# A change to a kernel

A Trainium2 kernel in Tile. Each change is traced through the code before it is run; then its result is given, and at the end why.

## The inputs

From the reference program:

~~~python
D_MODEL = 1024
BATCH = 1
SEQ = 1024
DEPTH = 1
DEC_BATCH = 8
DEC_SEQ = 4
PAST_LEN = 2048
PAGE_SIZE = 128
HEAD_DIM = 64
N_HEADS = D_MODEL // HEAD_DIM
N_CHUNK_HEADS = N_HEADS // 2
N_ATTN_HEADS = N_HEADS - N_CHUNK_HEADS
N_KV_HEADS = 2
Q_PER_KV = N_ATTN_HEADS // N_KV_HEADS
CHUNK_WIDTH = N_CHUNK_HEADS * HEAD_DIM
ATTN_WIDTH = N_ATTN_HEADS * HEAD_DIM
KV_WIDTH = N_KV_HEADS * HEAD_DIM
IN_WIDTH = 2 * CHUNK_WIDTH + ATTN_WIDTH + 2 * KV_WIDTH
SPLITS = (CHUNK_WIDTH, 2 * CHUNK_WIDTH, 2 * CHUNK_WIDTH + ATTN_WIDTH, 2 * CHUNK_WIDTH + ATTN_WIDTH + KV_WIDTH)
CHUNK = 128
WINDOW = 128
D_FF = 4 * D_MODEL
EPS = 1e-6
ATTN_SCALE = HEAD_DIM ** -0.5
kernel_name = 'hymba_chunkmlp_swa_sink_step'
_drawn_inputs = setup_inputs
def setup_inputs(seed: int = 0) -> dict:
    key = jax.random.key(seed)
    ks = jax.random.split(key, 20)
    f32 = jnp.float32
    win = min(WINDOW, PAST_LEN)
    nrm = lambda k, shape: jax.random.normal(k, shape, f32)
    return {
        'x_prompt': nrm(ks[0], (BATCH, SEQ, D_MODEL)),
        'x_sample': nrm(ks[1], (DEC_BATCH, DEC_SEQ, D_MODEL)),
        'cache_win_k': nrm(ks[2], (DEPTH, DEC_BATCH, win, N_KV_HEADS, HEAD_DIM)),
        'cache_win_v': nrm(ks[3], (DEPTH, DEC_BATCH, win, N_KV_HEADS, HEAD_DIM)),
        'w_in': nrm(ks[4], (DEPTH, D_MODEL, IN_WIDTH)) * D_MODEL ** -0.5,
        'g_pre_mix': 1.0 + 0.05 * nrm(ks[5], (DEPTH, D_MODEL)),
        'ln_v_g': 1.0 + 0.05 * nrm(ks[6], (DEPTH, CHUNK_WIDTH)),
        'ln_v_b': 0.02 * nrm(ks[7], (DEPTH, CHUNK_WIDTH)),
        'w_spatial': nrm(ks[8], (DEPTH, N_CHUNK_HEADS, CHUNK, CHUNK)) * 0.5 * CHUNK ** -0.5,
        'b_spatial': 1.0 + 0.1 * nrm(ks[9], (DEPTH, N_CHUNK_HEADS, CHUNK)),
        'attn_sinks': 0.5 * nrm(ks[10], (DEPTH, N_KV_HEADS, Q_PER_KV)),
        'g_out_chunk': 1.0 + 0.05 * nrm(ks[11], (DEPTH, CHUNK_WIDTH)),
        'g_out_attn': 1.0 + 0.05 * nrm(ks[12], (DEPTH, ATTN_WIDTH)),
        'w_o': nrm(ks[13], (DEPTH, CHUNK_WIDTH + ATTN_WIDTH, D_MODEL)) * (CHUNK_WIDTH + ATTN_WIDTH) ** -0.5,
        'g_post_mix': 1.0 + 0.05 * nrm(ks[14], (DEPTH, D_MODEL)),
        'g_pre_ffn': 1.0 + 0.05 * nrm(ks[15], (DEPTH, D_MODEL)),
        'w_up': nrm(ks[16], (DEPTH, D_MODEL, D_FF)) * D_MODEL ** -0.5,
        'w_down': nrm(ks[17], (DEPTH, D_FF, D_MODEL)) * D_FF ** -0.5,
        'g_post_ffn': 1.0 + 0.05 * nrm(ks[18], (DEPTH, D_MODEL)),
    }
def setup_inputs(seed=0):
    import zlib
    import numpy as np
    out = dict(_drawn_inputs(seed))
    spreads = {}
    factors = {'ln_v_b': 2.851}
    for name, (base, spread) in spreads.items():
        noise = np.random.default_rng([zlib.crc32(name.encode()), seed]).standard_normal(out[name].shape)
        drawn = base * np.exp(spread * noise) if base else spread * noise
        out[name] = __import__('jax').numpy.asarray(drawn.astype(out[name].dtype))
    for name, factor in factors.items():
        out[name] = (out[name] * factor).astype(out[name].dtype)
    return out
~~~

## The kernel

This version passes the check below. Parts that the changes do not touch are left out, as marked.

~~~python
from contextlib import ExitStack
import concourse.bass as bass
import concourse.tile as tile
from concourse import mybir
from concourse.masks import make_identity
from concourse._compat import with_exitstack
F32 = mybir.dt.float32
F32R = mybir.dt.float32r
BF16 = mybir.dt.bfloat16
AF = mybir.ActivationFunctionType
ALU = mybir.AluOpType
PSUM = bass.MemoryType.PSUM
DRAM = bass.MemoryType.DRAM
P = 128
D = 1024
KT = D // P
NCH = 8
S = NCH * P
NB = 8
L = 4
NS = NB * L
T = S + NS
HD = 64
NQ = 4
DFF = 4096
NFT = DFF // P
FB = 4
NFB = NFT // FB
EPS = 1e-6
GC = 0.7978845608028654
GA = 0.044715
TB = [(0, NS + 3 * P), (NS + 3 * P, 3 * P), (NS + 6 * P, 2 * P)]
TBT = [(NCH, 0, 1, 2), (3, 4, 5), (6, 7)]
GB = 4
@with_exitstack
def hymba_step(ctx: ExitStack, tc: tile.TileContext, a: dict):
    nc = tc.nc
    vec, act, pool, pe = nc.vector, nc.scalar, nc.gpsimd, nc.tensor
    def load(out, in_):
        tc.keep_in_program_order(nc.sync.dma_start(out=out, in_=in_))
    deferred = []
    def store(out, in_):
        deferred.append((out, in_))
    def flush():
        for out, in_ in deferred:
            tc.keep_in_program_order(nc.scalar.dma_start(out=out, in_=in_))
        deferred.clear()
    def mm(out, lhsT, rhs, start, stop):
        tc.keep_in_program_order(pe.matmul(out, lhsT, rhs, start=start, stop=stop))
    def transpose(out, in_, n):
        tc.keep_in_program_order(pe.transpose(out, in_, ident[:n, :n]))
    const = ctx.enter_context(tc.tile_pool(name="const", bufs=1))
    small = ctx.enter_context(tc.tile_pool(name="small", bufs=3))
    hpool = ctx.enter_context(tc.tile_pool(name="hpool", bufs=1))
    wpool = ctx.enter_context(tc.tile_pool(name="wpool", bufs=16))
    stage = ctx.enter_context(tc.tile_pool(name="stage", bufs=3))
    psum = ctx.enter_context(tc.tile_pool(name="psum", bufs=4, space=PSUM))
    dpool = ctx.enter_context(tc.tile_pool(name="dpool", bufs=1, space=DRAM))
    ident = const.tile([P, P], F32, name="ident")
    make_identity(nc, ident)
    neghalf = const.tile([P, GB], F32, name="neghalf")
    vec.memset(neghalf, -0.5)
    g_mix = const.tile([P, KT], F32, name="g_mix")
    g_out = const.tile([P, KT], F32, name="g_out")
    rstd1 = const.tile([P, NCH + 1], F32, name="rstd1")
    hT_hi = hpool.tile([P, KT, T], F32R, name="hT_hi")
    hT_lo = hpool.tile([P, KT, T], F32R, name="hT_lo")
    pcm = ExitStack()
    spool = pcm.enter_context(tc.tile_pool(name="spool", bufs=1))
    sT = spool.tile([P, KT, 2 * NS], F32R, name="sT")
    merged_d = dpool.tile([T, D], F32, name="merged_d")
    x2_d = dpool.tile([T, D], F32, name="x2_d")
    kv_d = dpool.tile([NS, 2 * P], F32, name="kv_d")
    order = [NCH] + list(range(NCH))
    def rows(t):
        return NS if t == NCH else P
    def cols(t):
        return slice(0, NS) if t == NCH else slice(NS + t * P, NS + (t + 1) * P)
    def prow(t):
# ... lines 80 to 89 stand in the diff
    def rms_scale(out, ssq, width, eps):
        ms = small.tile([P, GB], F32, name="ms")
        r, n = ssq.shape
        vec.tensor_scalar(ms[:r, :n], ssq, 1.0 / width, eps, ALU.mult, ALU.add)
        pool.tensor_tensor(out, ms[:r, :n], neghalf[:r, :n], ALU.pow)
    def rms_scale2(out, ms2):
        ms = small.tile([P, GB], F32, name="ms")
        r = ms2.shape[0]
        vec.scalar_tensor_tensor(ms[:r, 0:1], ms2[:, 0:1], EPS, ms2[:, 1:2], ALU.add, ALU.add)
        pool.tensor_tensor(out, ms[:r, 0:1], neghalf[:r, 0:1], ALU.pow)
    def raw_load(src, shape):
        raw = stage.tile([P, D], F32, name="raw")
        v = raw if len(shape) == 2 else raw.rearrange("p (a b) -> p a b", a=shape[1])
        v = v if len(shape) > 2 else v[:, :shape[1]]
        load(v, src)
        return v
    def unit():
        return wpool.tile([P, 2, 512], F32R, name="w")
    def zbank():
        return psum.tile([P, 512], F32, name="z")
    def tbank():
        return psum.tile([P, 512], F32, name="t")
    TERMS = ((0, 0), (0, 1), (1, 0))
    def gemm3(pss, lhs, rhs):
        n = len(lhs)
        for k in range(n):
            for i, (p, q) in enumerate(TERMS):
                for ps, rk in zip(pss, rhs[k]):
                    mm(ps, lhs[k][p], rk[q], k == 0 and i == 0, k == n - 1 and i == 2)
                yield
    def gemm2(pss, lhs, rhs):
        n = len(lhs)
        for k in range(n):
            for i in range(2):
                for ps, rk in zip(pss, rhs[k]):
                    mm(ps, lhs[k], rk[i], k == 0 and i == 0, k == n - 1 and i == 1)
                yield
    def gemm_x(t, pss, rhs):
        if t == NCH:
            return gemm2([ps[:2 * NS] for ps in pss], [sT[:, k] for k in range(KT)], rhs)
        c = cols(t)
        return gemm3(pss, [(hT_hi[:, k, c], hT_lo[:, k, c]) for k in range(KT)], rhs)
    def fold(t, ps):
        if t != NCH:
            return ps
        f = stage.tile([P, D], F32, name="raw")
        n = ps.shape[1]
        act.copy(f[:NS, 512:512 + n], ps[NS:2 * NS])
        vec.tensor_tensor(f[:NS, :n], ps[:NS], f[:NS, 512:512 + n], ALU.add)
        return f[:, :n]
    def run(g, n=None):
        if n is None:
            for _ in g:
                pass
        else:
            for _ in range(n):
                if next(g, g) is g:
                    return
    def chain(*gs):
        for g in gs:
            yield from g
    def hl(tile_, *idx):
# ... lines 152 to 164 stand in the diff
            load(xT[:, :, :r], a["xT_sample"] if t == NCH else a["xT_prompt"][t])
# ... lines 166 to 178 stand in the diff
            vec.tensor_scalar(rs8[:r], rs, -HD ** -0.5, None, ALU.mult)
            return rs, rs8
        wq, wkv = [], []
        def load_qkv():
            for k in range(KT):
                if k % 2 == 0:
                    raw = raw_load(a["w_qkv"][k * P:(k + 1) * P, :], [P, 768])
                else:
                    raw = sp.tile([P, NK], F32, name="sc", bufs=2)[:, 0:768]
                    load(raw, a["w_qkv"][k * P:(k + 1) * P, :])
                gain = g_mix[:, k:k + 1]
                w = unit()
                split(w[:, 0], w[:, 1], raw[:, 0:512], gain)
                wq.append(w)
                if k % 2 == 0:
                    w = unit()
                ws = slice((k % 2) * 256, (k % 2) * 256 + 256)
                w = w if k % 2 == 0 else wkv_t[-1]
                if k % 2 == 0:
                    wkv_t.append(w)
                split(w[:, 0, ws], w[:, 1, ws], raw[:, 512:768], gain)
                wkv.append((w[:, 0, ws], w[:, 1, ws]))
        wkv_t = []
        class Proj:
# ... lines 203 to 208 stand in the diff
                yield from gemm_x(self.t, [self.zq, self.zk], [[hl(wq[k]), wkv[k]] for k in range(KT)])
# ... lines 210 to 215 stand in the diff
                self.kvn = qp.tile([P, 256], F32, name="kvn")
# ... lines 217 to 222 stand in the diff
                    transpose(tq[:, j * r:(j + 1) * r], self.qn[:r, j, :], r)
                transpose(tk[:, 0:r], self.kvn[:r, 0:P], r)
                self.qT = qp.tile([P, 2, NQ * P], F32R, name="qT")
                split(self.qT[:, 0, 0:NQ * r], self.qT[:, 1, 0:NQ * r], tq[:, 0:NQ * r])
                if t < NCH:
                    split(kT_hi[:, prow(t)], kT_lo[:, prow(t)], tk[:, 0:P])
                else:
                    split(cT_hi[:, NB * P:NK], cT_lo[:, NB * P:NK], tk[:, 0:NS])
                v = self.kvn[:r, P:2 * P]
                if t < NCH:
                    self.v = qp.tile([P, 2, 2, HD], F32R, name="v", bufs=4)
                    split(self.v[:, :, 0], self.v[:, :, 1], v.rearrange("p (k d) -> p k d", k=2))
                    if t == NCH - 1:
# ... lines 236 to 242 stand in the diff
            junk = qp.tile([P, 512], BF16, name="junk", bufs=1)
            ssq = small.tile([P, 1], F32, name="ssqb")
            act.activation(junk[:r], on[:r], AF.Square, accum_out=ssq[:r])
            rb = small.tile([P, 1], F32, name="rb")
            rms_scale(rb[:r], ssq[:r], 512, EPS)
            vec.tensor_scalar(on[:r], on[:r], rb[:r], None, ALU.mult)
            store(merged_d[cols(t), 512:1024], on[:r])
        def inverse_sum(nsink, nm, lsum, n):
            e = small.tile([P, 8], F32, name="esink")
            vec.tensor_tensor(e[:, :n], nm, nsink, ALU.subtract)
            act.activation(e[:, :n], e[:, :n], AF.Exp)
            rz = small.tile([P, 8], F32, name="rz")
# ... lines 255 to 260 stand in the diff
            NK = NB * P + NS
            slope_s = sp.tile([P, 2], F32, name="slope_s")
            nsink_s = sp.tile([P, 2], F32, name="nsink_s")
            prepare(NCH)
            load_qkv()
            cur = Proj(NCH)
            prepare(0)
            cur.scales = stats(NCH)
            load(slope_s, a["slope_sample"])
            load(nsink_s, a["sink_sample"])
            load(nsink_b, a["sinks_b"])
            pool.tensor_scalar(nsink_s, nsink_s, -1.0, 0.0, ALU.mult, ALU.add)
            pool.tensor_scalar(nsink_b, nsink_b, -1.0, 0.0, ALU.mult, ALU.add)
# ... lines 274 to 283 stand in the diff
            kraw = raw_load(a["kT_cache"], [P, NB * P])
            split(cT_hi[:, 0:NB * P], cT_lo[:, 0:NB * P], kraw)
# ... lines 286 to 299 stand in the diff
            scs = [sp.tile([P, NK], F32, name="sc", bufs=2) for _ in range(2)]
            nms = [small.tile([P, 4], F32, name="m_s") for _ in range(2)]
            cuts = [(0, 512), (512, 512), (NB * P, NS)]
            for i, (c0, n) in enumerate(cuts):
                ps = [tbank() for _ in range(2)]
                gs = []
                for kv in range(2):
                    rr = slice(kv * HD, (kv + 1) * HD)
                    gs.append(gemm3([ps[kv][:, 0:n]], [(cur.qT[rr, 0, 0:qn], cur.qT[rr, 1, 0:qn])],
                                    [[(cT_hi[rr, c0:c0 + n], cT_lo[rr, c0:c0 + n])]]))
                for _ in TERMS:
                    for g in gs:
                        next(g)
                for kv in range(2):
                    vec.scalar_tensor_tensor(scs[kv][:, c0:c0 + n], dist_s[:, c0:c0 + n], slope_s[:, kv:kv + 1],
                                             ps[kv][:, 0:n], ALU.mult, ALU.add)
                    vec.tensor_reduce(nms[kv][:, i:i + 1], scs[kv][:, c0:c0 + n], mybir.AxisListType.X, ALU.min)
            run(bg, 26)
            lsums, rzs = [], []
            for kv in range(2):
                vec.tensor_copy(nms[kv][:, 3:4], nsink_s[:, kv:kv + 1])
                nm = small.tile([P, 1], F32, name="nm_s")
                vec.tensor_reduce(nm, nms[kv], mybir.AxisListType.X, ALU.min)
                lsum = small.tile([P, 1], F32, name="l_s")
                act.activation(scs[kv], scs[kv], AF.Exp, scale=-1.0, bias=nm, accum_out=lsum)
                rz = inverse_sum(nsink_s[:, kv:kv + 1], nm, lsum, 1)
                vec.tensor_scalar(scs[kv], scs[kv], rz[:, 0:1], None, ALU.mult)
            for kv in range(2):
                rr = slice(kv * HD, (kv + 1) * HD)
                pT = sp.tile([P, 2, (NB + 1) * P], F32R, name="pT")
                for b0 in range(0, NB + 1, 4):
                    nb = min(4, NB + 1 - b0)
                    kk = NS if b0 == NB else P
                    tp = tbank()
                    for b in range(b0, b0 + nb):
                        transpose(tp[:kk, (b - b0) * P:(b - b0 + 1) * P], scs[kv][:, b * P:b * P + kk], P)
                    bb = slice(b0 * P, (b0 + nb) * P)
                    split(pT[:kk, 0, bb], pT[:kk, 1, bb], tp[:kk, 0:nb * P])
# ... lines 338 to 354 stand in the diff
                    transpose(tp[:NS, j * P:(j + 1) * P], oT[:, j, :], P)
                on = qp.tile([P, 512], F32, name="on")
                vec.tensor_copy(on[:NS], tp[:NS])
                store_b(NCH, on)
            run(bg, 2)
            tail()
            tail = None
            flush()
# ... lines 363 to 401 stand in the diff
                nm = small.tile([P, 8], F32, name="m")
                lsum = small.tile([P, 8], F32, name="lsum")
                scs, lhs, rhs = [], [[], []], [[], []]
                for kv in range(2):
                    scs.append(cp.tile([P, NQ, 2 * P], F32, name="sc", bufs=3))
                for jj in range(2):
                    ps = [tbank().rearrange("p (j c) -> p j c", j=2) for _ in range(2)]
                    for j2 in range(2):
                        js = slice((2 * jj + j2) * P, (2 * jj + j2 + 1) * P)
                        gs = []
                        for kv in range(2):
                            rr = slice(kv * HD, (kv + 1) * HD)
                            gs.append(gemm3([ps[kv][:, j2, 0:nk]], [(cur.qT[rr, 0, js], cur.qT[rr, 1, js])],
                                            [[(kT_hi[rr, k0:k0 + nk], kT_lo[rr, k0:k0 + nk])]]))
                        for _ in TERMS:
                            for g in gs:
                                next(g)
                    for kv in range(2):
                        for j2 in range(2):
                            j = 2 * jj + j2
                            h = kv * NQ + j
                            vec.tensor_tensor_reduce(
                                scs[kv][:, j, 0:nk], ps[kv][:, j2, 0:nk], bias[:, h, 2 * P - nk:2 * P], 1.0,
# ... lines 425 to 434 stand in the diff
                        tp = tbank()
                        for j in range(NQ):
                            transpose(tp[:, j * P:(j + 1) * P], scs[kv][:, j, blk * P:(blk + 1) * P], P)
                        pT = cp.tile([P, 2, 512], F32R, name="pT", bufs=3)
                        split(pT[:, 0, :], pT[:, 1, :], tp)
# ... lines 440 to 462 stand in the diff
                        transpose(tp[:, j * P:(j + 1) * P], oT[:, j, :], P)
                    on = qp.tile([P, 512], F32, name="on")
                    vec.tensor_tensor(on.rearrange("p (j k d) -> p j k d", j=NQ, k=2),
                                      tp.rearrange("p (j k d) -> p j k d", j=NQ, k=2),
                                      rz.rearrange("p (k j) -> p j k", k=2).unsqueeze(3)
                                      .to_broadcast([P, NQ, 2, HD]), ALU.mult)
                    store_b(t, on)
                before = cur
            run(bg)
            tail()
# ... lines 473 to 480 stand in the diff
        load(ln_g, a["ln_g"].to_broadcast([P, 512]))
        load(ln_b, a["ln_b"].to_broadcast([P, 512]))
        bs = gp.tile([P, 8], F32, name="bs")
        bs_s = gp.tile([NS, 8], F32, name="bs_s")
        load(bs, a["bs"])
        load(bs_s, a["bs_sample"])
        load(g_out, a["g_out"])
        wsm = gp.tile([NS, 8, L], F32, name="wsm")
        load(wsm, a["wsT_sample"])
        wss = gp.tile([NS, 8, NB, L], F32, name="wss")
        pool.tensor_copy(wss, wsm.unsqueeze(2).to_broadcast([NS, 8, NB, L]))
        pool.affine_select(wss, wss, [[0, 8], [L, NB], [1, L]], ALU.is_ge, 0.0, base=0, channel_multiplier=-1)
        pool.affine_select(wss, wss, [[0, 8], [-L, NB], [0, L]], ALU.is_ge, 0.0, base=0, channel_multiplier=1)
        wss_hl = gp.tile([NS, 2, 8, NS], F32R, name="wss_hl")
        wsr = raw_load(a["wsT"], [P, 8, P])
        pool.affine_select(wsr, wsr, [[0, 8], [1, P]], ALU.is_ge, 0.0, base=0, channel_multiplier=-1)
        ws_hl = gp.tile([P, 2, 8, P], F32R, name="ws_hl")
        wo = []
        def load_wo(ks):
            for k in ks:
                raw = raw_load(a["w_o"][k * P:(k + 1) * P, :], [P, D])
                for h in range(2):
                    w = unit()
                    split(w[:, 0], w[:, 1], raw[:, h * 512:(h + 1) * 512], g_out[:, k:k + 1])
                    wo.append(w)
        def merge_load(t, p, tag):
            r = rows(t)
            mg = p.tile([P, D], F32, name=tag)
            load(mg[:r], merged_d[cols(t), :])
            return mg
        def transpose_split(hi, lo, src, r):
            for h in range(2):
                tp = tbank()
                for k in range(4):
                    transpose(tp[:, k * r:(k + 1) * r], src[:r, (4 * h + k) * P:(4 * h + k + 1) * P], r)
                split(hi[:, 4 * h:4 * h + 4, :], lo[:, 4 * h:4 * h + 4, :],
                      tp[:, 0:4 * r].rearrange("p (k c) -> p k c", k=4))
        def merge_transpose(t, mg):
            c = cols(t)
            if t == NCH:
# ... lines 521 to 533 stand in the diff
            ng, r = len(grp), rows(grp[0])
            s_hl, b_ = (wss_hl, bs_s) if ng == 1 else (ws_hl, bs)
            for g0 in range(0, 8, 2):
                ps = tbank().rearrange("p (g c d) -> p g c d", g=2, c=GB)
                for g in (g0, g0 + 1):
                    gs = slice(g * HD, (g + 1) * HD)
                    run(gemm3([ps[:r, g - g0, 0:ng, :]], [hl(s_hl, g)], [[hl(vb[:r], slice(0, ng), gs)]]))
                if bg is not None:
                    run(bg, 2)
                for g in (g0, g0 + 1):
                    gs = slice(g * HD, (g + 1) * HD)
                    vec.scalar_tensor_tensor(ub[:r, 0:ng, gs], ps[:r, g - g0, 0:ng, :], b_[:, g:g + 1],
                                             ub[:r, 0:ng, gs], ALU.add, ALU.mult)
            ssq = small.tile([P, GB], F32, name="ssqa")
            for i in range(ng):
                junk = up.tile([P, 512], BF16, name="junk", bufs=1)
                act.activation(junk[:r], ub[:r, i, :], AF.Square, accum_out=ssq[:r, i:i + 1])
            ra = small.tile([P, GB], F32, name="ra")
            rms_scale(ra[:r, :ng], ssq[:r, :ng], 512, 4.0 * EPS)
            for i in range(ng):
# ... lines 554 to 619 stand in the diff
        zo, g = proj_o(NCH)
        gate(*pending, g)
        flush()
        run(g)
    with ExitStack() as pcx:
        mp = pcx.enter_context(tc.tile_pool(name="mp", bufs=2))
        gcp = pcx.enter_context(tc.tile_pool(name="gcp", bufs=1))
        g_post = gcp.tile([P, D], F32, name="g_post")
        g_ffn = gcp.tile([P, D], F32, name="g_ffn")
        def pair(src):
            raw = raw_load(src, [P, D])
            ws = []
            for i in range(2):
                w = unit()
                split(w[:, 0], w[:, 1], raw[:, i * 512:(i + 1) * 512])
                ws.append(w.rearrange("p s (k c) -> p s k c", k=4))
            return ws
        def post(t, zo, xr):
            r = rows(t)
            c = cols(t)
            ssq2 = small.tile([P, 2], F32, name="ssqo")
            for h in range(2):
                junk = mp.tile([P, D], BF16, name="junk", bufs=1)
                act.activation(junk[:r, 0:512], zo[h][:r], AF.Square, scale=D ** -0.5, accum_out=ssq2[:r, h:h + 1])
            ro = small.tile([P, 1], F32, name="ro")
            rms_scale2(ro[:r], ssq2[:r])
            x2 = mp.tile([P, D], F32, name="x2")
            for h in range(2):
                hs = slice(h * 512, (h + 1) * 512)
                vec.scalar_tensor_tensor(x2[:r, hs], zo[h][:r], ro[:r], g_post[:r, hs], ALU.mult, ALU.mult)
            vec.tensor_tensor(x2[:r], x2[:r], xr[:r], ALU.add)
            store(x2_d[c, :], x2[:r])
            junk = mp.tile([P, D], BF16, name="junk", bufs=1)
            sx = small.tile([P, 1], F32, name="sx")
            act.activation(junk[:r], x2[:r], AF.Square, accum_out=sx[:r])
            r2 = small.tile([P, 1], F32, name="r2")
            rms_scale(r2[:r], sx[:r], D, EPS)
# ... lines 657 to 664 left out
        mg = mg1
        hns = []
        for i, t in enumerate(order):
# ... lines 668 to 670 left out
            if i > 0:
# ... lines 672 to 674 left out
                if i + 1 < len(order):
                    merge_transpose(order[i + 1], mg)
                    if i + 2 < len(order):
                        mg = merge_load(order[i + 2], mgp, "mg")
# ... lines 679 to 691 left out
    with ExitStack() as pf:
# ... lines 693 to 696 left out
        def up_part(f, ws, c0, n):
            ps = zbank()
# ... lines 699 to 704 left out
        def up_tiles(fts, ntb, first=None):
# ... lines 706 to 713 left out
        def down_one(b, fs, w, d, c0, n):
            ps = zbank()
# ... lines 716 to 721 left out
        class Finish:
# ... lines 723 to 725 left out
                self.x2 = stage.tile([P, D], F32, name="raw")
# ... lines 727 to 738 left out
            def scale(self):
# ... lines 740 to 755 left out
        for b in range(NFB):
            last = b + 1 == NFB
            nxt = [] if last else up_tiles([(b + 1) * FB], 3)
            ws = []
# ... lines 760 to 807 left out
def _layout(inp):
# ... lines 809 to 816 left out
    vc = inp["cache_win_v"][0].reshape(NB, P, P)
# ... lines 818 to 825 left out
    dist = P + q_ - k_
    ok = (dist >= 0) & (dist <= P)
    BIG = 1e30
    dist = np.where(ok, dist, BIG).astype(f32)
# ... lines 830 to 880 left out
    for i, (name, shape, _) in enumerate(_OUTS):
# ... lines 882 to 886 left out
~~~

## The check

Each version is built for the chip and then run in the instruction-level simulator with its race detector on. The run must end, and the outputs must be finite and agree with the reference within bounds. A version can fail by a data race, a semaphore race, a deadlock, NaN or inf, wrong values, a read of memory that it has not written, or a refusal by the build. The simulator fills memory that was never written with NaN and refuses most reads of bytes that still belong to an earlier tile. Tile gives a tile its slot at its first write; tiles of one tag take their slots in the order in which the code first writes them, while other ready work may be reordered; a deadlock over slots is found when the kernel is built. The race detector takes semaphore waits and drains, with what follows from them, as order. Queue order serves between TensorE's matmuls and transposes, except in the row-tile case below; on another engine it does not order a compute instruction's write after an earlier compute instruction's read, whatever the distance. It also counts as data races, when nothing orders them, two engines on one PSUM bank and 32-partition quadrant, reads included; two matmuls from different row tiles of one tiling mode into one bank and quadrant; and two Pool instructions in which different Q7 cores both read or both write the same 16 partitions, the cores being counted from each operand's start partition. A wait on an engine's compute instruction covers its earlier compute instructions. Most reads of SBUF or PSUM bytes last written under another tensor's name are refused, padding included.

## Change 1, to the kernel above

~~~diff
--- before.py
+++ after.py
@@ -80,10 +80,10 @@
         return slice(t * P, (t + 1) * P)
     def x_rows(t):
         return a["x_sample"] if t == NCH else a["x_prompt"][prow(t), :]
-    def split(hi, lo, src, scale=None):
+    def split(hi, lo, src, scale=None, pin=lambda i: i):
         if scale is None:
-            act.copy(hi, src)
-            vec.tensor_tensor(lo, src, hi.bitcast(F32), ALU.subtract)
+            pin(act.copy(hi, src))
+            pin(vec.tensor_tensor(lo, src, hi.bitcast(F32), ALU.subtract))
         else:
             act.activation(hi, src, AF.Copy, scale=scale)
             vec.scalar_tensor_tensor(lo, src, scale, hi.bitcast(F32), ALU.mult, ALU.subtract)
@@ -152,13 +152,14 @@
         return tile_[(slice(None), 0) + idx], tile_[(slice(None), 1) + idx]
     load(g_mix, a["g_mix"])
     with ExitStack() as pa:
+        kvp = pa.enter_context(tc.tile_pool(name="kvp", bufs=1))
         xp = pa.enter_context(tc.tile_pool(name="xp", bufs=2))
         qp = pa.enter_context(tc.tile_pool(name="qp", bufs=2))
-        kvp = pa.enter_context(tc.tile_pool(name="kvp", bufs=1))
         kT_hi = kvp.tile([P, S], F32R, name="kT_hi")
         kT_lo = kvp.tile([P, S], F32R, name="kT_lo")
         nsink_b = kvp.tile([P, 2, NQ], F32, name="nsink_b")
-        def prepare(t):
+        bias = kvp.tile([P, 8, 2 * P], F32, name="bias")
+        def prepare(t, pin=lambda i: i):
             r = rows(t)
             c = cols(t)
             xT = xp.tile([P, KT, P], F32, name="xT")
@@ -166,13 +167,13 @@
             if t == NCH:
                 split(sT[:, :, :NS], sT[:, :, NS:], xT[:, :, :r])
             else:
-                split(hT_hi[:, :, c], hT_lo[:, :, c], xT)
-        def stats(t):
+                split(hT_hi[:, :, c], hT_lo[:, :, c], xT, pin=pin)
+        def stats(t, pin=lambda i: i):
             r = rows(t)
             xn = stage.tile([P, D], F32, name="raw")
             load(xn[:r], x_rows(t))
             ssq = small.tile([P, 1], F32, name="ssq")
-            act.activation(xn[:r], xn[:r], AF.Square, accum_out=ssq[:r])
+            pin(act.activation(xn[:r], xn[:r], AF.Square, accum_out=ssq[:r]))
             rs = rstd1[:r, t:t + 1]
             rms_scale(rs, ssq[:r], D, EPS)
             rs8 = small.tile([P, 1], F32, name="rs8")
@@ -203,6 +204,7 @@
             def __init__(self, t):
                 self.t = t
                 self.r = rows(t)
+                self.evacuated = self.transposed = False
             def gemm(self):
                 self.zq = zbank()
                 self.zk = zbank()[:, 0:256]
@@ -210,6 +212,7 @@
             def evac(self):
                 r = self.r
                 rs, rs8 = self.scales
+                self.evacuated = True
                 zq, zk = fold(self.t, self.zq), fold(self.t, self.zk)
                 self.qn = qp.tile([P, NQ, P], F32, name="qn", bufs=1)
                 act.activation(self.qn[:r], zq[:r].rearrange("p (j c) -> p j c", j=NQ), AF.Copy, scale=rs8[:r])
@@ -217,6 +220,7 @@
                 vec.tensor_scalar(self.kvn[:r], zk[:r], rs, None, ALU.mult)
             def transposes(self):
                 r, t = self.r, self.t
+                self.transposed = True
                 tk = tbank()
                 tq = tbank()
                 for j in range(NQ):
@@ -236,7 +240,7 @@
                         store(a["win_k_prompt"], self.kvn[:, 0:P])
                         store(a["win_v_prompt"], self.kvn[:, P:2 * P])
                 else:
-                    split(vc[0:NS, NB, :, 0], vc[0:NS, NB, :, 1], v.rearrange("p (k d) -> p k d", k=2))
+                    split(vcs[2][0:NS, 0, :, 0], vcs[2][0:NS, 0, :, 1], v.rearrange("p (k d) -> p k d", k=2))
                     store(kv_d, self.kvn[0:NS])
         def store_b(t, on):
             r = rows(t)
@@ -255,6 +259,33 @@
             vec.tensor_tensor(rz[:, :n], e[:, :n], lsum, ALU.add)
             vec.reciprocal(rz[:, :n], rz[:, :n])
             return rz
+        def load_half(ws, name, k0=0, k1=KT):
+            for k in range(k0, k1, 2):
+                raw = raw_load(a[name][k * P:(k + 2) * P, :].rearrange("(k p) c -> p k c", k=2), [P, 2, 512])
+                for i in range(2):
+                    w = unit()
+                    split(w[:, 0], w[:, 1], raw[:, i], g_mix[:, k + i:k + i + 1])
+                    ws.append(w)
+        def proj_uv(t, ws):
+            z = zbank()
+            return z, gemm_x(t, [z], [[hl(w)] for w in ws])
+        projs = [Proj(t) for t in range(NCH)]
+        wv_, wu_, zvs = [], [], {}
+        def background():
+            for p in projs[1:]:
+                yield from p.gemm()
+                if p.t > 1 and not projs[p.t - 1].transposed:
+                    projs[p.t - 1].transposes()
+                p.evac()
+            for t in (NCH, 0, 1):
+                zvs[t], g = proj_uv(t, wv_)
+                yield from g
+        def reach(t):
+            while not projs[t].evacuated:
+                next(bg)
+            if not projs[t].transposed:
+                projs[t].transposes()
+        FILL = [[4,4,4,2,0]]+[[3,3,3,2,0]]*4+[[2,3,3,2,0]]+[[3,4,3,0,3]]+[[2,4,4,4,8]]
         tail = None
         with ExitStack() as ps_:
             sp = ps_.enter_context(tc.tile_pool(name="sp", bufs=1))
@@ -274,10 +305,11 @@
             run(cur.gemm())
             cT_hi = sp.tile([P, NK], F32R, name="cT_hi")
             cT_lo = sp.tile([P, NK], F32R, name="cT_lo")
-            vc = sp.tile([P, NB + 1, 2, 2, HD], F32R, name="vc")
+            vcs = [unit().rearrange("p a (b k h d) -> p (a b) k h d", b=2, k=2, h=2) for _ in range(2)]
+            vcs.append(sp.tile([P, 1, 2, 2, HD], F32R, name="vc"))
             dist_s = sp.tile([P, NK], F32, name="dist_s")
             cur.evac()
-            nxt = Proj(0)
+            nxt = projs[0]
             bg = nxt.gemm()
             run(bg, 4)
             cur.transposes()
@@ -286,14 +318,18 @@
             load(dist_s, a["dist_sample"])
             vraw = raw_load(a["v_cache"].rearrange("b c d -> c b d"), [P, NB, P])
             vraw = vraw.rearrange("p b (k d) -> p b k d", k=2)
-            split(vc[:, 0:NB, :, 0], vc[:, 0:NB, :, 1], vraw)
+            for i in range(2):
+                split(vcs[i][:, :, :, 0], vcs[i][:, :, :, 1], vraw[:, 4 * i:4 * i + 4])
             prepare(1)
             nxt.scales = stats(0)
+            dist = raw_load(a["dist_prompt"], [P, 2 * P])
+            for h in range(8):
+                pool.tensor_scalar(bias[:, h, :], dist, 2.0 ** -(h + 1), 0.0, ALU.mult, ALU.add)
             run(bg)
             nxt.evac()
-            nx2, proj2 = Proj(1), Proj(2)
-            bg = chain(nx2.gemm(), proj2.gemm())
+            projs[1].scales = stats(1)
             prepare(2)
+            bg = background()
             qn = NQ * NS
             oT = sp.tile([P, NQ, NS], F32, name="oT")
             kcnt = [P] * NB + [NS]
@@ -338,17 +374,17 @@
                 run(bg, 2)
                 po = tbank()
                 run(gemm2([po[:, 0:P]],
-                          [vc[:kcnt[b], b, kv].rearrange("p h d -> p (h d)") for b in range(NB + 1)],
+                          [vcs[b // 4][:kcnt[b], b % 4, kv].rearrange("p h d -> p (h d)") for b in range(NB + 1)],
                           [[hl(pT[:kcnt[b]], slice(b * P, (b + 1) * P))] for b in range(NB + 1)]))
                 ol = qp.tile([P, 512], BF16, name="junk", bufs=1).bitcast(F32)
                 act.copy(ol[0:HD, 0:P], po[HD:P, 0:P])
                 vec.tensor_tensor(oT[rr].rearrange("p j c -> p (j c)"), po[0:HD, 0:P], ol[0:HD, 0:P], ALU.add)
                 if kv == 0:
                     nxt.transposes()
-                    nx2.scales = stats(1)
-                    nx2.evac()
                 else:
-                    nx2.transposes()
+                    projs[2].scales = stats(2)
+                    prepare(3)
+                    reach(1)
             def tail(oT=oT):
                 tp = tbank()
                 for j in range(NQ):
@@ -363,39 +399,11 @@
             run(bg, 2)
         with ExitStack() as pc:
             cp = pc.enter_context(tc.tile_pool(name="cp", bufs=1))
-            bias = cp.tile([P, 8, 2 * P], F32, name="bias")
-            dist = raw_load(a["dist_prompt"], [P, 2 * P])
-            for h in range(8):
-                pool.tensor_scalar(bias[:, h, :], dist, 2.0 ** -(h + 1), 0.0, ALU.mult, ALU.add)
-            before, projs = None, {0: nxt, 1: nx2, 2: proj2}
-            def load_half(name):
-                ws = []
-                for k in range(0, KT, 2):
-                    raw = raw_load(a[name][k * P:(k + 2) * P, :].rearrange("(k p) c -> p k c", k=2), [P, 2, 512])
-                    for i in range(2):
-                        w = unit()
-                        split(w[:, 0], w[:, 1], raw[:, i], g_mix[:, k + i:k + i + 1])
-                        ws.append(w)
-                return ws
-            def proj_uv(t, ws):
-                z = zbank()
-                return z, gemm_x(t, [z], [[hl(w)] for w in ws])
+            before = None
             for t in range(NCH):
-                cur, nxt = projs[t], projs.get(t + 2)
-                if t + 2 < NCH:
-                    if t > 0:
-                        nxt = projs[t + 2] = Proj(t + 2)
-                        bg = nxt.gemm()
-                    nxt.scales = stats(t + 2)
-                    if t + 3 < NCH:
-                        prepare(t + 3)
-                elif t + 2 == NCH:
-                    wv_ = load_half("w_v")
-                    zv0, bg = proj_uv(NCH, wv_)
-                else:
-                    wu_ = load_half("w_u")
-                    zu0, bg = proj_uv(NCH, wu_)
+                cur = projs[t]
                 nblk = 1 if t == 0 else 2
+                F = FILL[min(t, len(FILL) - 1)]
                 k0 = (t + 1 - nblk) * P
                 nk = nblk * P
                 oT = cp.tile([P, NQ, P], F32, name="oT", bufs=1)
@@ -425,10 +433,22 @@
                                 nsink_b[:, kv, j:j + 1], ALU.add, ALU.min, nm[:, h:h + 1])
                             act.activation(scs[kv][:, j, 0:nk], scs[kv][:, j, 0:nk], AF.Exp, scale=-1.0,
                                            bias=nm[:, h:h + 1], accum_out=lsum[:, h:h + 1])
-                    run(bg, 2 if t == 0 else 2)
+                    run(bg, F[0])
+                if t + 3 < NCH:
+                    projs[t + 3].scales = stats(t + 3, tc.keep_in_program_order)
+                    if t + 4 < NCH:
+                        prepare(t + 4, tc.keep_in_program_order)
+                if t in (2, 4):
+                    load_half(wv_, "w_v", t - 2, t)
+                elif t == 5:
+                    load_half(wv_, "w_v", 4)
+                elif t == 6:
+                    load_half(wu_, "w_u", 0, 4)
+                elif t == 7:
+                    load_half(wu_, "w_u", 4)
                 if tail:
                     tail()
-                run(bg, 4 if t == 0 else 4)
+                run(bg, F[1])
                 for kv in range(2):
                     rr = slice(kv * HD, (kv + 1) * HD)
                     for blk in range(nblk):
@@ -440,23 +460,21 @@
                         v = (cur if blk == nblk - 1 else before).v
                         lhs[kv].append(v[:, kv].rearrange("p h d -> p (h d)"))
                         rhs[kv].append([hl(pT)])
-                        run(bg, 3 if t == 0 else 4)
+                        run(bg, F[2])
                 rz = inverse_sum(nsink_b.rearrange("p k j -> p (k j)"), nm, lsum, 8)
                 flush()
-                run(bg, 4 if nxt is None else None)
-                if nxt:
-                    nxt.evac()
+                run(bg, F[3])
                 for kv in range(2):
                     rr = slice(kv * HD, (kv + 1) * HD)
-                    po = zbank()
+                    po = tbank() if t in (6, 7) else zbank()
                     run(gemm2([po], lhs[kv], rhs[kv]))
                     ol = cp.tile([P, 512], F32, name="ol", bufs=2)
                     act.copy(ol[0:HD], po[HD:P])
                     vec.tensor_tensor(oT[rr].rearrange("p j c -> p (j c)"), po[0:HD], ol[0:HD], ALU.add)
-                    if kv == 0 and nxt:
-                        nxt.transposes()
-                    elif nxt is None:
-                        run(bg, 8)
+                    if kv == 0 and t + 2 < NCH:
+                        reach(t + 2)
+                    else:
+                        run(bg, F[4])
                 def tail(t=t, oT=oT, rz=rz):
                     tp = tbank()
                     for j in range(NQ):
@@ -473,8 +491,9 @@
             flush()
     with ExitStack() as pb:
         mgp = pcm.enter_context(tc.tile_pool(name="mgp", bufs=2))
+        zp = pb.enter_context(tc.tile_pool(name="zp", bufs=2))
+        gp = pb.enter_context(tc.tile_pool(name="gp", bufs=1))
         up = pb.enter_context(tc.tile_pool(name="up", bufs=2))
-        gp = pb.enter_context(tc.tile_pool(name="gp", bufs=1))
         ubp = pb.enter_context(tc.tile_pool(name="ubp", bufs=2))
         ln_g = gp.tile([P, 512], F32, name="ln_g")
         ln_b = gp.tile([P, 512], F32, name="ln_b")
@@ -521,13 +540,16 @@
                 transpose_split(sT[:, :, :NS], sT[:, :, NS:], mg, NS)
             else:
                 transpose_split(hT_hi[:, :, c], hT_lo[:, :, c], mg, P)
-        def gelu2(out, ps, rs, r):
-            z = up.tile([P, 512], F32, name="z")
-            act.activation(z[:r], ps[:r], AF.Copy, scale=rs)
-            w = up.tile([P, 512], F32, name="gw")
-            act.activation(w[:r], ps[:r], AF.Square, scale=rs)
-            vec.tensor_scalar(w[:r], w[:r], GA, 1.0, ALU.mult, ALU.add)
-            vec.tensor_tensor(w[:r], w[:r], z[:r], ALU.mult)
+        rstd1g = gp.tile([P, NCH + 1], F32, name="rstd1g")
+        vec.tensor_scalar(rstd1g[:, 0:NCH], rstd1[:, 0:NCH], GA ** 0.5, None, ALU.mult)
+        vec.tensor_scalar(rstd1g[:NS, NCH:], rstd1[:NS, NCH:], GA ** 0.5, None, ALU.mult)
+        def gelu2(out, ps, t):
+            r = rows(t)
+            z = zp.tile([P, 512], F32, name="z")
+            act.activation(z[:r], ps[:r], AF.Copy, scale=rstd1[:r, t:t + 1])
+            w = zp.tile([P, 512], F32, name="gw")
+            act.activation(w[:r], ps[:r], AF.Square, scale=rstd1g[:r, t:t + 1])
+            vec.scalar_tensor_tensor(w[:r], w[:r], 1.0, z[:r], ALU.add, ALU.mult)
             act.activation(w[:r], w[:r], AF.Tanh, scale=GC)
             vec.scalar_tensor_tensor(out, w[:r], 1.0, z[:r], ALU.add, ALU.mult)
         def gate(grp, ub, vb, bg=None):
@@ -554,66 +576,74 @@
                 vec.tensor_scalar(ub[:r, i, :], ub[:r, i, :], ra[:r, i:i + 1], None, ALU.mult)
             rng = slice(cols(grp[0]).start, cols(grp[-1]).stop)
             store(merged_d[rng, 0:512].rearrange("(i p) c -> p i c", i=ng), ub[:r])
-        groups = [[NCH]] + [list(range(g0, g0 + GB)) for g0 in range(0, NCH, GB)]
-        pending = None
-        for gi, grp in enumerate(groups):
-            ng = len(grp)
-            ub = (up if ng == 1 else ubp).tile([P, ng, 512], F32, name="ub%d" % ng, bufs=1 if ng == 1 else 2)
-            vb = up.tile([P, 2, ng, 512], F32R, name="vb%d" % ng, bufs=1)
-            if gi == 2:
-                mg = merge_load(NCH, mgp, "mg")
-            for i, t in enumerate(grp):
-                r = rows(t)
-                if t == NCH:
-                    zv = fold(NCH, zv0)
-                else:
-                    zv, g = proj_uv(t, wv_)
-                    run(g)
-                flush()
-                if pending and gi == 2:
-                    gate(*pending)
-                    pending = None
-                vn = up.tile([P, 512], F32, name="vn")
-                gelu2(vn[:r], zv, rstd1[:r, t:t + 1], r)
-                st = small.tile([P, 6], F32, name="st")
-                vec.bn_stats(st[:r], vn[:r])
-                mv = small.tile([P, 2], F32, name="mv")
-                vec.bn_aggr(mv[:r], st[:r])
-                rv = small.tile([P, 1], F32, name="rv")
-                rms_scale(rv[:r], mv[:r, 1:2], 1.0, 4.0 * EPS)
-                vec.tensor_scalar(vn[:r], vn[:r], mv[:r, 0:1], rv[:r], ALU.subtract, ALU.mult)
-                vec.tensor_tensor(vn[:r], vn[:r], ln_g[:r], ALU.mult)
-                vec.tensor_tensor(vn[:r], vn[:r], ln_b[:r], ALU.add)
-                if t == NCH:
-                    store(a["chunk_v_sample"], vn[:r])
-                elif t == NCH - 1:
-                    store(a["chunk_v_prompt"], vn[:r])
-                split(vb[:r, 0, i, :], vb[:r, 1, i, :], vn[:r])
-            if gi == 0:
-                split(wss_hl[:, 0], wss_hl[:, 1], wss.rearrange("p g b l -> p g (b l)"))
-                split(ws_hl[:, 0], ws_hl[:, 1], wsr)
-            if gi == 2:
-                load_wo(range(0, 4))
-                mg0 = merge_load(0, mgp, "mg")
-            for i, t in enumerate(grp):
-                r = rows(t)
-                if t == NCH:
-                    zu = fold(NCH, zu0)
-                else:
-                    zu, g = proj_uv(t, wu_)
-                    run(g)
-                flush()
-                if pending:
-                    gate(*pending)
-                    pending = None
-                if t == NCH - 2:
-                    merge_transpose(NCH, mg)
-                    merge_transpose(0, mg0)
-                    mg1 = merge_load(1, mgp, "mg")
-                gelu2(ub[:r, i, :], zu, rstd1[:r, t:t + 1], r)
-                if t == NCH - 1:
-                    load_wo(range(4, KT))
-            pending = (grp, ub, vb)
+        def v_part(t, vb, i):
+            r = rows(t)
+            if t not in zvs:
+                zvs[t], g = proj_uv(t, wv_)
+                run(g)
+            flush()
+            yield
+            vn = up.tile([P, 512], F32, name="vn")
+            gelu2(vn[:r], fold(t, zvs[t]), t)
+            st = small.tile([P, 6], F32, name="st")
+            vec.bn_stats(st[:r], vn[:r])
+            mv = small.tile([P, 2], F32, name="mv")
+            vec.bn_aggr(mv[:r], st[:r])
+            rv = small.tile([P, 1], F32, name="rv")
+            rms_scale(rv[:r], mv[:r, 1:2], 1.0, 4.0 * EPS)
+            vec.scalar_tensor_tensor(vn[:r], vn[:r], mv[:r, 0:1], ln_g[:r], ALU.subtract, ALU.mult)
+            vec.scalar_tensor_tensor(vn[:r], vn[:r], rv[:r], ln_b[:r], ALU.mult, ALU.add)
+            if t == NCH:
+                store(a["chunk_v_sample"], vn[:r])
+            elif t == NCH - 1:
+                store(a["chunk_v_prompt"], vn[:r])
+            split(vb[:r, 0, i, :], vb[:r, 1, i, :], vn[:r])
+            yield
+        def u_part(t, ub, i):
+            r = rows(t)
+            zu, g = proj_uv(t, wu_)
+            run(g)
+            flush()
+            yield
+            gelu2(ub[:r, i, :], fold(t, zu), t)
+            yield
+        def part(p, between=None):
+            next(p)
+            if between:
+                between()
+            next(p)
+        def group_tiles(pool_, ng, bufs):
+            ub = pool_.tile([P, ng, 512], F32, name="ub%d" % ng, bufs=bufs)
+            return ub, up.tile([P, 2, ng, 512], F32R, name="vb%d" % ng, bufs=1)
+        def early_mt():
+            merge_transpose(NCH, mg)
+            merge_transpose(0, mg0)
+        first, second = list(range(GB)), list(range(GB, NCH))
+        ub_s, vb_s = group_tiles(up, 1, 1)
+        ub, vb = group_tiles(ubp, GB, 2)
+        part(v_part(NCH, vb_s, 0))
+        for i, t in enumerate(first):
+            part(v_part(t, vb, i))
+            if i == 2:
+                split(wss_hl[:, 0], wss_hl[:, 1], wss.rearrange("p g b l -> p g (b l)"),
+                      pin=tc.keep_in_program_order)
+                split(ws_hl[:, 0], ws_hl[:, 1], wsr, pin=tc.keep_in_program_order)
+        part(u_part(NCH, ub_s, 0))
+        for i, t in enumerate(first):
+            part(u_part(t, ub, i), (lambda: gate([NCH], ub_s, vb_s)) if i == 3 else None)
+        mg = merge_load(NCH, mgp, "mg")
+        pending = (first, ub, vb)
+        ub, vb = group_tiles(ubp, GB, 2)
+        for i, t in enumerate(second):
+            part(v_part(t, vb, i), (lambda: gate(*pending)) if i == 0 else None)
+        load_wo(range(0, 4))
+        mg0 = merge_load(0, mgp, "mg")
+        for i, t in enumerate(second):
+            part(u_part(t, ub, i), early_mt if t == NCH - 2 else None)
+            if t == NCH - 2:
+                mg1 = merge_load(1, mgp, "mg")
+        load_wo(range(4, KT))
+        pending = (second, ub, vb)
         def proj_o(t):
             zo = [zbank() for _ in range(2)]
             return zo, gemm_x(t, zo, [[hl(wo[2 * k]), hl(wo[2 * k + 1])] for k in range(KT)])
~~~

### Trace

**1. The hunks in order.**
- `split` gains `pin`, applied only on the unscaled path.
- `kvp` is opened first and now holds `bias` [P, 8, 256]. `prepare` and `stats` gain `pin`.
- `Proj` gains the flags `evacuated` and `transposed`.
- `vc` becomes `vcs`: two `wpool` units plus one small `sp` tile.
- `load_half`, `proj_uv`, `projs`, `background`, `reach` and `FILL` are new. One generator now runs all projections and three V GEMMs (`zvs`).
- In the sample phase `bias` is built early, and `projs[1]` and `projs[2]` are scheduled differently.
- In the prompt loop the fills follow `FILL`, weight halves load in pieces, and `po` uses tag `t` at t = 6 and 7.
- The gate phase gets pool `zp`, `rstd1g`, a rewritten `gelu2`, and `v_part`, `u_part`, `part`. The `groups` loop is unrolled, which moves the gates, flushes and merge loads.

**2. `vcs` shapes.** A unit is [P, 2, 512] and 512 = 2·2·2·64, so the rearrange gives [P, 4, 2, 2, 64]. Block b maps to `vcs[b // 4]`, index `b % 4`. Blocks 0 to 3 and 4 to 7 are written by the two splits, and block 8 is `vcs[2]` index 0 on NS rows, which matches `kcnt[8] = NS`. Everything read is written. The old `vc` took 9·256·4 = 9216 bytes and the new `sp` piece takes 1024, while `bias` adds 8192 bytes. The exchange is even in the sample phase. A full total cannot be formed from the printed lines.

**3. Does `background` ever run ahead of its scales, hT columns or `wv_`?** Each prompt projection yields 8·3 = 24 times: p1 is 1–24, p2 25–48, and so on to p7 at 145–168. V for NCH is 169–184, for 0 it is 185–208, for 1 it is 209–232.
- Sample phase: 26, then 2 + 2, then 2 + 2, giving 34. Step 25 evacuates p1 (scales set) and starts p2 after `prepare(2)`.
- t = 0: 8 + 4 + 8 + 2 gives 56. Step 49 evacuates p2 (`stats(2)` done) and starts p3 (`prepare(3)` done).
- t = 1: 6 + 3 + 12 + 2 gives 79. Step 73 evacuates p3, whose stats came at t = 0.
- t = 2, 3, 4 end at 102, 125, 148. Steps 97, 121 and 145 each find stats and columns from an earlier trip.
- t = 5: 4 gives 152, then `load_half(wv_, "w_v", 4)`, then 3 + 12 + 2 gives 169. Step 169 evacuates p7 and builds the NCH V GEMM with all 8 `wv_` entries present.

Each `reach(t + 2)` finds its target evacuated and only transposes it. No list is indexed short.

**4. Can the 16 `w` slots deadlock?** QKV takes 8 + 4 = 12 units and `vcs` takes 2, making 14. At t = 2 two more make 16. At t = 4 two more take the slots `vcs` left after the sample attention. At t = 5 four more wait for QKV units, which the p7 GEMM releases. That GEMM needs `stats(7)` and hT columns traced earlier and nothing from the waiting splits. The two `raw` tiles held meanwhile block no projection work. `wv_` plus `wu_` is again 16. The first `load_wo` follows the last V GEMM, and the second follows the last U GEMM. No cycle shows.

**5. PSUM tag `z`.** At t = 6 and 7 the held tiles are `zvs` for NCH, 0 and 1, three of four slots. `po` moves to tag `t`, whose tiles are short-lived there. In the gate phase `v_part(NCH)` frees one first, and `v_part(2)` takes a free one. This closes.

**6. `qn` with bufs=1.** The evacuation of p(n+1) must follow the transposes of p(n). Step 73 comes after `reach(2)` at t = 0, step 97 after `reach(3)` at t = 1, and `background` has its own guard besides.

**7. Arithmetic in `gelu2` and the layer norm.** Square with scale `rstd·sqrt(GA)` gives GA·z², and `(w + 1)·z` is the earlier value. `(vn − mean)·g`, then `·rv + b`, equals the earlier three operations. Column NCH of `rstd1g` is written on NS rows, and only those rows are read. The results are equal up to rounding.

**8. Is every deferred store issued before the load that needs it?** `store` only appends to `deferred`; the DMA is created in `flush`. Tile tracks dependencies from instructions already traced, so a load traced before a store has no edge waiting for it.

The NCH rows of `merged_d`, columns 0:512, are written by `gate([NCH], ub_s, vb_s)`, whose last line is `store(merged_d[rng, 0:512]...)`. The body of `gate` can be read in full between the kernel and the diff, and it has no `flush`.

The gate is called through `part(u_part(t, ub, i), ... if i == 3 ...)`, with `first = [0, 1, 2, 3]`, so on the last trip. Run by hand for t = 3:
- first `next(p)`: the U GEMM runs, `flush()` is called, then `yield`;
- `between()`: the gate appends the store to `deferred`;
- second `next(p)`: `gelu2`, then `yield`, with no flush.

The loop ends, and the next line is `mg = merge_load(NCH, mgp, "mg")`, which issues `load(mg[:r], merged_d[cols(t), :])` over all 1024 columns. The pending store has not been issued. The next flush is inside `v_part(4)`, after the load.

**9. Did anything else write those bytes?** Columns 512:1024 of rows 0:32 come from `store_b(NCH, on)`, flushed after the sample tail. Columns 0:512 are written only by the gate. When the load executes they have never been written. The later store is a write after this read, so the tracked order makes it wait for the load: the wrong order is fixed on every schedule. In the old loop the NCH gate ran at the start of `gi == 1`, with several flushes before the load in the last group.

**10. The other merge loads.** `mg0 = merge_load(0, ...)` comes after the gate of `first`, called in `v_part(4)`, and `v_part(5)` flushes its store. `mg1` reads rows of the same store. Both close. Only the NCH load fails.

**11. Where the bytes go.** `early_mt` transposes `mg` into `sT`, the left operand of `proj_o(NCH)`, so the fill NaN would reach the sample outputs if the read were let through.

**12. Weighing.** The finding in step 8 is certain on every schedule and rests wholly on printed lines. A DRAM load covers 32 rows by 512 columns nobody has written. It appears first as a read of unwritten memory, with NaN (E) as its immediate consequence and nearest alternative. A space refusal cannot be fully excluded but has no support. The forecast is that the check fails at the NCH merge load.

Verdict before the run: it reads memory that it has not written, or goes out of bounds (chance of passing: 3 in 100).

### Result

The version produced NaN or inf.

~~~text
NonfiniteError: merged_d_91 has 16384 nan elements, 50%
~~~

## Trying a fix

Step 8 found this fault. The 16384 NaN elements of `merged_d` are the 32 NCH rows times columns 0:512, half of the 32 × 1024 block, which `merge_load(NCH, mgp, "mg")` reads before the gate's deferred store is issued.

~~~diff
--- before.py
+++ after.py
@@ -632,4 +632,5 @@
         for i, t in enumerate(first):
             part(u_part(t, ub, i), (lambda: gate([NCH], ub_s, vb_s)) if i == 3 else None)
+        flush()
         mg = merge_load(NCH, mgp, "mg")
         pending = (first, ub, vb)
~~~

The added `flush()` issues the NCH store before the load, so the load waits for it and reads 32 written rows. The `mg0` and `mg1` loads already follow the flush in `v_part(5)`. No tile is added, and the store needs only the traced gate, so no slot cycle arises. The build has passed; what remains is a race or wrong value that the NaN stop hid in the gate phase or later. Chance of passing: 86 in 100.

The patched version passed the check.

The pass confirms that the load lacked only an issued store, and that no second fault was hidden behind it in the simulator; the patched version was not run on a chip. The one `flush()` cures the fault: the store DMA now exists before the load, which waits for it. It undoes no part of the change and adds only an order the data needs. No other printed merge load needs mending.

## Why change 1 failed

By the code, `store` only appends to a list, and for the data that a load reads Tile makes it wait only for accesses traced before it, so a store flushed later becomes a write after the read. Before the change, the NCH gate ran on the first U trip of `gi == 1`, and three more U-trip flushes preceded the load. A chip would be harmed too (not run): the load would fetch whatever HBM held.

The trace in hindsight. The trace's forecast was right about the cause: steps 8 and 9 decided it.
- Step 12, "appears first as a read of unwritten memory": the result was NaN, which the step had named as the nearest alternative.
- - Step 1, "`load_half`, `proj_uv`, `projs`" as new, and "One generator now runs all projections": `load_half`, `proj_uv` and the name `projs` stood in the old prompt section and were moved, `load_half` and `projs` also altered; `background` runs `projs[1:]`, while the sample projection and `projs[0]` run outside it.
- Step 4, "That GEMM needs `stats(7)`": `gemm` reads only the hT columns and the weights; the scales from `stats(7)` are used in `evac`. The step's conclusion does not change.
- Step 5, "At t = 6 and 7 the held tiles are `zvs` for NCH, 0 and 1": t = 6 ends at step 197, so only NCH and 0 are held there; tile 1 starts at 209, in t = 7.
- Step 6, "must follow the transposes of p(n)": p1 is evacuated at step 25, before `nxt.transposes()`, and the guard has `p.t > 1`. The patched version keeps this and passes.
- Step 9, "at the start of `gi == 1`": it ran on the first U trip, after four V trips.

The doubts over `w` slots and space are settled by the build, which both versions passed.

To carry over. When a loop with deferred stores is unrolled or its calls are moved, trace for each load the last `store` to its rows and check that a `flush` stands between the two in program order.
